# A change to a kernel

A Trainium2 kernel in raw Bass. Each change is traced through the code before it is run; then its result is given, and at the end why.

## The inputs

From the reference program:

~~~python
D_MODEL = 1024
BATCH = 1
SEQ = 512
DEPTH = 1
CHUNK = 64
QBLK = 128
A_QBLK = CHUNK
HEAD_DIM = 64
A_HEADS = 8
A_DIM = A_HEADS * HEAD_DIM
IDX_HEADS = 8
IDX_DIM = 64
TOPK_MAX = 256
B_HEADS = 8
B_DIM = B_HEADS * HEAD_DIM
C_HEADS = 4
C_HEAD_DIM = 128
C_DIM = C_HEADS * C_HEAD_DIM
N_MEM = 256
N_BRANCH = 3
D_FF = ((8 * D_MODEL // 3 + 255) // 256) * 256
REL_BUCKETS = 32
REL_MAX_DIST = 128
EPS = 1e-6
SPLIT_SIZES = (A_DIM, A_DIM, A_DIM, IDX_HEADS * IDX_DIM, IDX_DIM, IDX_HEADS,
               B_DIM, B_DIM, B_DIM, C_DIM, N_BRANCH * D_MODEL)
N_IN = sum(SPLIT_SIZES)
DEPTH_2 = 2
N_A = DEPTH_2 // 2
N_B = DEPTH_2 - N_A
PLE_DIM = 256
ROPE_THETA = 10000.0
A_HEADS_2 = 4
A_DQK = 128
A_DV = 256
A_QK = A_HEADS_2 * A_DQK
A_VW = A_HEADS_2 * A_DV
A_CONV = 4
A_CHUNK = 64
A_COLS = 2 * A_QK + 3 * A_VW + 2 * A_HEADS_2
B_KV_HEADS = 4
B_HD = 128
DILATED_GROUPS = ((128, 1), (512, 4), (2048, 16))
B_GROUPS = len(DILATED_GROUPS)
B_QW = B_GROUPS * B_KV_HEADS * B_HD
def setup_inputs(seed=0):
    out = dict(first_inputs(seed))
    for name, value in second_inputs(seed + 1).items():
        if name != "x":
            out[name + "_2"] = value
    return out
def setup_inputs(seed=0):
    import zlib
    import numpy as np
    out = dict(_drawn_inputs(seed))
    spreads = {}
    factors = {'b_gate': 8.0,
     'g_mem': 8.0,
     'g_mix_post': 3.319,
     'g_ffn_pre': 3.147,
     'g_ffn_post': 4.719,
     'hnorm_a_2': 3.598,
     'norm_kv_2': 8.0,
     'knorm_2': 8.0,
     'norm_b_2': 8.0,
     'qnorm_b_2': 8.0,
     'ple_norm_2': 7.307}
    for name, (base, spread) in spreads.items():
        noise = np.random.default_rng([zlib.crc32(name.encode()), seed]).standard_normal(out[name].shape)
        drawn = base * np.exp(spread * noise) if base else spread * noise
        out[name] = __import__('jax').numpy.asarray(drawn.astype(out[name].dtype))
    for name, factor in factors.items():
        out[name] = (out[name] * factor).astype(out[name].dtype)
    return out
~~~

## The kernel

This version passes the check below. Parts that the changes do not touch are left out, as marked.

~~~python
from contextlib import ExitStack
import math
import numpy as np
import concourse.bass as bass
from concourse import mybir
F32 = mybir.dt.float32
F32R = mybir.dt.float32r
ALU = mybir.AluOpType
ACT = mybir.ActivationFunctionType
AX_X = mybir.AxisListType.X
ds = bass.ds
P = 128
S = 512
# ... lines 14 to 23 left out
BUCKETS = 32
SPAN = 640
# ... lines 26 to 74 left out
SQ = {n: i for i, n in enumerate(["ident", "ntri", "nones", "bmask", "mmask", "adm"])}
TILE_AT = [0, 512, 1024, 896]
TILE_N = [512, 384, 256, 128]
PACK = 1280
ROW_AT = [0, 128, 384, 768]
def constants():
    p, f = np.arange(P)[:, None], np.arange(P)[None, :]
    sq = np.zeros((P, len(SQ), P), np.float32)
    sq[:, SQ["ident"]] = p == f
    sq[:, SQ["ntri"]] = -1.0 * (p >= f)
    sq[:, SQ["nones"]] = -1.0
    sq[:, SQ["bmask"]] = p < f
    sq[:, SQ["mmask"]] = np.where(p <= f, 0.0, NEG)
    sq[:, SQ["adm"]] = np.where((p < 64) & (f >= 64), FILL, 0.0)
    rel = (np.arange(SPAN) - 511).astype(np.int32)
    n = np.abs(rel)
    ratio = np.log(np.maximum(n, 1).astype(np.float32) / np.float32(8)) / np.float32(math.log(16)) * np.float32(8)
    large = np.minimum(8 + ratio.astype(np.float32).astype(np.int32), 15)
    bucket = np.where(rel > 0, 16, 0) + np.where(n < 8, n, large)
    onehot = (np.arange(BUCKETS)[:, None] == bucket[None, ::-1]).astype(np.float32)
    inv = np.float32(10000.0) ** (-np.arange(0, 128, 2, dtype=np.float32) / np.float32(128))
    ang = np.arange(S, dtype=np.float32)[:, None] * inv[None, :]
    rope = np.stack([np.cos(ang), np.sin(ang)], 1).astype(np.float32)
    q, k = p, np.arange(4 * P)[None, :] - 3 * P
    dil = np.zeros((P, 256 + 512 + 512), np.float32)
    dist = q - k
# ... lines 101 to 111 stand in the diff
LAG_T, LAG_OUT = 3, 4
BESIDE_C = [("iq", 0, 0, 5), ("iq", 1, 5, 8), ("aqk", 0, 13, 7)]
BESIDE_A = [("bqk", s, 8 * s, 8) for s in range(4)]
SCORE_STEPS = [6, 7, 8, 9, 10, 11, 14, 15, 16, 17, 18, 19]
IK_W = 72
def in_step(beside, step):
    return [(stage, s, b, k) for stage, s, first, steps in beside for b in range(2) for k in range(KD)
            if first + (KD * b + k) * steps // (2 * KD) == step]
def slabs_begun(beside, step):
    return [p[:2] for p in in_step(beside, step - 1) if p[2:] == (0, 0)]
def slabs_finished(beside, step):
    return [p[:2] for p in in_step(beside, step - 1) if p[2:] == (1, KD - 1)]
def score_pairs(step):
    return [(j, j // 3, 1 + j % 3) for j, at_step in enumerate(SCORE_STEPS) if at_step == step]
def score_bank(j):
    return 2 if j < 6 else 0
def word_of(u):
    return 4 * (u % 4)
def at(base, i, o, unroll=2):
    return base + o + unroll * i, (base + o) % 2, (base + o) // 2 + unroll // 2 * i
def over_slabs(eng, stage, body, first=0, count=None, unroll=2):
    n = COUNT[stage] - first if count is None else count
    full = n // unroll if n > unroll else 0
    if full:
        with eng.Fori(0, full) as i:
            for s in range(unroll):
                body(i, first + s, first + s + unroll * i)
    for s in range(full * unroll, n):
        body(0, first + s, first + s)
def build(nc, A):
    ctx = ExitStack()
    with ctx:
        _program(nc, A, ctx)
def _program(nc, A, ctx):
    SB0 = 16512
    ARENA = 115
    def place(name, kib, words, dtype=F32, parts=P):
        return nc.alloc_sbuf_tensor_at(name, [parts, words], dtype, offset=SB0 + int(kib * 1024))
    def arena(name, kib, words, dtype=F32, parts=P):
        return place(name, ARENA + kib, words, dtype, parts)
    def sem(name):
        return ctx.enter_context(nc.semaphore(name))
    resid = place("resid", 0, NT * D)
    R3 = resid[:].rearrange("p (t d) -> p t d", t=NT)
    raw = place("raw", 16, 2 * SLAB)
    w_hi = place("w_hi", 32, 2 * SLAB, F32R)
    w_lo = place("w_lo", 48, 2 * SLAB, F32R)
    h_hi = place("h_hi", 64, KD * S, F32R)
    h_lo = place("h_lo", 80, KD * S, F32R)
# ... lines 161 to 167 stand in the diff
    def small(name, words):
        t = place(name, SMALL[0], words)
        SMALL[0] += -(-words * 4 // 32) * 32 / 1024
        assert SMALL[0] <= ARENA
        return t
    NN = len(NORMS)
    sumsq = small("sumsq", NN * NT * 4)
    meansq = small("meansq", NN * NT)
    rstd = small("rstd", NN * NT)
    half_neg = small("half_neg", 16)
    iw = small("iw", NT * 8)
    negmax = small("negmax", 16)
    total = small("total", 16)
    inverse = small("inverse", 16)
    gate_bias = small("gate_bias", 2)
    a_col = small("a_col", 16)
    em_col = small("em_col", 16)
    den = small("den", 16)
    den_inv = small("den_inv", 16)
    head_ss = small("head_ss", 16)
    head_ms = small("head_ms", 16)
    head_rs = small("head_rs", 16)
    top8 = small("top8", 24)
    def const(name):
        return sq[:, SQ[name] * P:(SQ[name] + 1) * P]
    ROW = NT * D
# ... lines 194 to 212 left out
    sums_r = place("sums_r", 103.5, 2 * P, F32R)
    aqkT = arena("aqkT", 32, 8 * S)
    ya_hi, ya_lo = arena("ya_hi", 32, 4 * S, F32R), arena("ya_lo", 40, 4 * S, F32R)
    av = arena("av", 58, NT * HALF)
    onehot = arena("onehot", 54, SPAN, parts=BUCKETS)
    rel_sb = arena("rel_sb", 57, 8, parts=BUCKETS)
    bias_row = arena("bias_row", 60, SPAN, parts=8)
    bias = arena("bias", 66, 8 * S)
    offset = [arena(f"offset{a}", 53 + 2 * a, S) for a in range(2)]
    prob = [arena(f"prob{a}", 82 + 2 * a, S) for a in range(4)]
    probT = [place(f"probT{a}", 99.5 + 2 * a, S) for a in range(2)]
    merged_hi, merged_lo = arena("merged_hi", 48, KD * S, F32R), arena("merged_lo", 64, KD * S, F32R)
    gate = [arena(f"gate{a}", 80 + 2 * a, S) for a in range(2)]
    term, summed = arena("term", 84, S), arena("summed", 86, S)
    rows_out = arena("rows_out", 0, ROW)
    f_hi, f_lo = arena("f_hi", 0, NF * S, F32R), arena("f_lo", 44, NF * S, F32R)
    ff_sig, ff_prod = arena("ff_sig", 88, S), arena("ff_prod", 90, S)
    y_hi, y_lo = [ya_hi, yb_hi, yc_hi], [ya_lo, yb_lo, yc_lo]
    qk2T = arena("qk2T", 0, KD * S)
    V1W = 257
    v1 = arena("v1", 16, NT * 4 * V1W)
    o2, z2 = arena("o2", 33, ROW), arena("z2", 49, ROW)
    conv = [arena(f"conv{a}", 65 + 2 * a, S) for a in range(2)]
    convsig = [arena(f"convsig{a}", 69 + 2 * a, S) for a in range(2)]
    decay = [arena("decay0", 65, PACK), place("decay1", 80, PACK)]
# ... lines 238 to 243 stand in the diff
    pT_hi, pT_lo = place("pT_hi", 68, 2 * S, F32R), place("pT_lo", 72, 2 * S, F32R)
    hk_hi, hk_lo = arena("hk_hi", 0, KD * S, F32R), arena("hk_lo", 16, KD * S, F32R)
    xs_b = arena("xs_b", 48, ROW)
    k3, v3 = arena("k3", 40, NT * HALF), arena("v3", 32, NT * HALF)
    k3T, z3T = arena("k3T", 24, 4 * S), arena("z3T", 40, 4 * S)
    q3 = [arena(f"q3{g}", 48 + 8 * g, NT * HALF) for g in range(3)]
    q3T = arena("q3T", 0, 12 * S)
    rope_gc, rope_gs = arena("rope_gc", 72, NT * P), arena("rope_gs", 74, NT * P)
    rope_u = [arena("rope_u0", 76, HALF), arena("rope_u1", 82, HALF)]
    rope_sq = arena("rope_sq", 84, NT * HALF)
    p_rows2 = arena("p_rows2", 78, NT * 256)
    pT2_hi, pT2_lo = arena("pT2_hi", 48, 2 * S, F32R), arena("pT2_lo", 52, 2 * S, F32R)
    prob3 = [arena(f"prob3{a}", 64 + 6 * a, 3 * S) for a in range(4)]
    prob3T = [place(f"prob3T{a}", 80 + 2 * a, S) for a in range(2)]
    prob_y = place("prob_y", 84, S)
    y3_hi, y3_lo = place("y3_hi", 64, 4 * S, F32R), place("y3_lo", 72, 4 * S, F32R)
# ... lines 260 to 269 stand in the diff
    raw_init = sem("raw_init")
    t_done, t_hi, t_lo = sem("transposed"), sem("transposed_hi"), sem("transposed_lo")
    n_sq, n_ms, n_rs, n_xs = sem("norm_sumsq"), sem("norm_meansq"), sem("norm_rstd"), sem("norm_scaled")
    r_tile, r_cols, tile_done = sem("resid_tile_updated"), sem("resid_cols_updated"), sem("whole_tile_done")
    chain_v, chain_a = sem("vector_chain"), sem("scalar_chain")
    col_made, bias_mm, bias_row_made = sem("col_made"), sem("bias_mm"), sem("bias_row_made")
    x_mm, x_relu, x_acc = sem("index_mm"), sem("index_relu"), sem("index_acc")
    at_log, at_neg, at_exp, at_norm = sem("logits"), sem("logits_negated"), sem("exponents"), sem("probs")
    at_tr, at_trc, at_out, at_hi, at_lo = (sem(n) for n in ("probs_T", "probs_T_copied", "attn_out", "attn_hi", "attn_lo"))
    selected = sem("selected")
    sums_made, st_sl = sem("sums_constants"), sem("stick_sp_lo")
    at_y = sem("attn_bank_read")
    mask_made, offset_made = sem("masks_made"), sem("offset_made")
    st_z, st_ln, st_sp, st_r, st_a, st_am, st_pv, st_hi, st_lo = (sem(n) for n in (
        "stick_z", "stick_ln", "stick_sp", "stick_r", "stick_a", "stick_masked", "stick_pv", "stick_hi", "stick_lo"))
    cv, cv_sig = sem("conv_done"), sem("conv_sig")
    merge_step, ffn_step = sem("merge_step"), sem("ffn_step")
    lo_merged, lo_ffn, cv_mul = sem("merged_lo_made"), sem("ffn_lo_made"), sem("conv_first_silu")
    iw_T, iw_made = sem("index_weights_T"), sem("index_weights")
    m_abs, m_rows, m_colT, m_cols = (sem(n) for n in ("gate_rows_ln", "gate_rows", "gate_cols_T", "gate_cols"))
    m_s, m_e, m_em, m_w, m_out, m_h, m_ss, m_ms, m_rs, m_y = (sem(n) for n in (
        "mlstm_s", "mlstm_decay", "mlstm_masked", "mlstm_w", "mlstm_out", "mlstm_h", "mlstm_ss", "mlstm_ms", "mlstm_rs", "mlstm_y"))
    v1_ones = sem("v1_ones")
    rp_pow = sem("rope_k_pow")
    rp_sq, rp_ms, rp_rs, rp_done, rp_T, rp_Tc = (sem(n) for n in (
        "rope_squares", "rope_ms", "rope_rs", "rope_done", "rope_T", "rope_T_copied"))
    w_sum = sem("window_sums")
    iq_lo = sem("first_index_query_lo")
    seam_lo, rows_made = sem("seam_slab_lo_piece"), sem("projected_rows_gained")
    first_lo = sem("first_slabs_lo")
    out_done = sem("out_done")
# ... lines 301 to 310 left out
    def diagonals(buf):
        return [buf[:, 0:1024].rearrange("p (t c) -> p t c", t=2)[:, :, 0:P],
                buf[:, TILE_AT[3]:TILE_AT[3] + 2 * P].rearrange("p (t c) -> p t c", t=2)]
# ... lines 314 to 319 left out
    def _(sp):
        for t in range(2):
            sp.dma_start(mem_rows[:, t * D:(t + 1) * D], A["mem"][t * P:(t + 1) * P, :]).then_inc(ld_mem[t], 16)
        sp.dma_start(sq[:], A["c_sq"]).then_inc(ld_const, 16)
# ... lines 324 to 409 left out
    def _(pool):
# ... lines 411 to 515 left out
        for h in range(4):
            pool.wait_ge(m_e, h + 1)
            keep_causal(decay[h % 2], m_em, False)
# ... lines 519 to 557 left out
    def _(pe):
        def mm(out, lhsT, rhs, start, stop, **kw):
            return pe.matmul(out, lhsT, rhs, start=start, stop=stop, **kw)
        def mm3(out, l_hi, l_lo, r_hi, r_lo, start, stop):
            mm(out, l_hi, r_hi, start, False)
            mm(out, l_hi, r_lo, False, False)
            return mm(out, l_lo, r_hi, False, stop)
# ... lines 565 to 617 left out
        def gemm_T(stage, x_hi, x_lo, kt=KD, tok=S, first=0, count=None, after=None, whole=True):
# ... lines 619 to 630 left out
        def gemm_wide(stage, c, x_hi, x_lo, half, kt=KD, ready=None, bank_free=None, between=None, after_tile=None):
# ... lines 632 to 654 left out
        def gemm_rows(stage, x_hi, x_lo, kt=KD, tok=S, width=256, first=0, count=None, after=None, between=None, whole=True):
# ... lines 656 to 676 left out
        mm(banks[0:8, 2, 0:512], rel_sb[:], onehot[:, 0:512], True, True)
        mm(banks[0:8, 3, 0:SPAN - 512], rel_sb[:], onehot[:, 512:SPAN], True, True).then_inc(bias_mm, 1)
# ... lines 679 to 725 left out
        for step in range(16 + LAG_OUT):
            if step < 16:
                h, t = divmod(step, 4)
                attn_logits(U_C + step, lambda u: mm(banks[:, 4 + u % 2, 0:N_MEM], cqT[:, h * S + t * P:h * S + (t + 1) * P],
# ... lines 730 to 733 left out
            if step >= LAG_OUT:
# ... lines 735 to 741 left out
                for m in range(2):
                    ins = mm(banks[:, 7, t * P:(t + 1) * P], mv[:, m * HALF + h * P:m * HALF + (h + 1) * P],
# ... lines 744 to 750 left out
            for j, pair, t in score_pairs(step):
# ... lines 752 to 755 left out
                for b in range(2):
                    rows = slice(64 * b, 64 * b + 64)
                    mm(banks[:, score_bank(j) + b, 0:(t + 1) * P], iqT[rows, pair * S + t * P:pair * S + (t + 1) * P],
# ... lines 759 to 767 left out
        def pair_logits(n):
            pe.wait_ge(at_neg, U_A + n)
            for m in (n, n + 1):
# ... lines 771 to 773 left out
                mm(banks[:, 4 + m % 2, 0:w], aqkT[rows, (h // 2) * S + t * P:(h // 2) * S + (t + 1) * P],
                   aqkT[rows, (4 + h // 2) * S:(4 + h // 2) * S + w], True, True).then_inc(at_log, 1)
        def pair_outputs(n):
# ... lines 777 to 780 left out
            for kt in range(t + 1):
                for b in range(2):
                    h = 2 * pair + b
                    ins = mm(banks[64 * b:64 * b + 64, 7, t * P:(t + 1) * P], av[:, kt * HALF + h * 64:kt * HALF + (h + 1) * 64],
# ... lines 785 to 805 left out
        def stick_tiles(h):
            return [flat[:, stick_at(h) + TILE_AT[kt]:stick_at(h) + TILE_AT[kt] + TILE_N[kt]] for kt in range(NT)]
        def stick_z_mm(h, tiles):
            rows = slice(64 * (h % 2), 64 * (h % 2) + 64)
            for kt in tiles:
                ins = mm(stick_tiles(h)[kt], bqkT[rows, (4 + h // 2) * S + kt * P:(4 + h // 2) * S + (kt + 1) * P],
                         bqkT[rows, (h // 2) * S + kt * P:(h // 2 + 1) * S], kt != 3, False, skip_group_check=True)
            ins.then_inc(st_z, 1)
        def stick_sums(h, part, pairs):
            for jt, kt in pairs:
                off = (kt - jt) * P
                ins = mm(stick_tiles(h)[jt][:, off:], sums_r[:, 0:P] if jt == kt else sums_r[:, P:2 * P],
                         part[:, TILE_AT[kt]:TILE_AT[kt] + TILE_N[kt]], False, part is sp_lo and kt == NT - 1, skip_group_check=True)
            return ins
        def stick_pair(p):
# ... lines 821 to 823 left out
            for kt in range(NT):
                for b in range(2):
                    h = 2 * p + b
                    ins = mm(banks[64 * b:64 * b + 64, p % 2, kt * P:], bv[:, kt * HALF + h * 64:kt * HALF + (h + 1) * 64],
                             stick_a[h % 4][:, TILE_AT[kt]:TILE_AT[kt] + TILE_N[kt]], kt == 0, kt == NT - 1, skip_group_check=True)
# ... lines 829 to 942 left out
        by_halves("ffn", [(2 * slots[s], 2, ffn_weights(slots[s]), pieces_in("ffn_in", s, 3 * s + 1, in_turn)) for s in range(2)])
        body_ffn(0, 2, 2, pieces_in("ffn_in", 2, 7, [(0, 0), (0, 4), (1, 0), (1, 4)]))
        over_slabs(pe, "ffn_in", body_ffn, 3, NF - 3)
        gemm_whole("ffn_out", f_hi, f_lo, lambda k: pe.wait_ge(lo_ffn, k + 1))
        def gate_row_weights(w, b, k):
            return slot_of(w, BASE["gt2"] % 2)[:, k * P:(k + 1) * P]
        def qk_weights(w, b, k):
            return slot_of(w, BASE["qk2"] % 2)[:, k * 256 + b * P:k * 256 + (b + 1) * P]
        by_halves("a2", [(2 * (BASE["gt2"] % 2), 1, gate_row_weights, pieces_in("gt2", 0, 10, [(0, 0), (0, 4)])),
                         (2 * (BASE["qk2"] % 2), 2, qk_weights, pieces_in("qk2", 0, 11, [(0, 0), (0, 2), (0, 4), (0, 6)]))])
        qk_pieces = pieces_in("qk2", 1, 14, [(0, 0), (0, 2), (0, 4), (0, 6)])
        gemm_T("qk2", h_hi, h_lo, first=1, count=3, after=lambda k: qk_pieces(0, k), whole=False)
        gemm_wide("v2", 0, h_hi, h_lo, 1)
        wait_emptied(EV_A["v2"], EV_V["v2"])
        gemm_wide("v2", 1, h_hi, h_lo, 0)
        for c in range(2):
            wait_emptied(EV_A["v2"] + 2 * (c + 1), EV_V["v2"] + 2 * (c + 1))
            gemm_wide("o2", c, h_hi, h_lo, 1 - c)
        for c in range(2):
            pe.wait_ge(ev_a, EV_A["o2"] + 4 * (c + 1))
            gemm_wide("z2", c, h_hi, h_lo, 1 - c)
        pe.wait_ge(m_rows, 2)
        pe.wait_ge(ev_v, EV_V["z2"] + 4)
        for n, row in enumerate((a_row, em_row)):
            for t in range(NT):
                ins = pe.transpose(banks[:, 6, 16 * n + 4 * t:16 * n + 4 * t + 4], row[:, t * P:(t + 1) * P], const("ident")[0:4, 0:4])
# ... lines 969 to 981 stand in the diff
                    ins = mm(flat[:, TILE_AT[kt]:TILE_AT[kt] + TILE_N[kt]], qk2T[:, (4 + h) * S + kt * P:(4 + h) * S + (kt + 1) * P],
                             qk2T[:, h * S + kt * P:(h + 1) * S], kt != 3, kt in (0, 2, 3), skip_group_check=True)
                ins.then_inc(m_s, 1)
            if step >= 1:
                h = step - 1
                if step == 1:
                    pe.wait_ge(m_cols, 2)
                if step == 4:
                    pe.wait_ge(m_w, 4)
                    transposes("y2", rows_of(o2), 2)
                for t in range(NT):
                    if h:
                        pe.wait_ge(m_h, 4 * (h - 1) + t + 1)
                    for kt in range(t + 1):
                        off = TILE_AT[kt] + (t - kt) * P
                        ins = mm(banks[:, 4 + t, 0:V1W], wts[h % 2][:, off:off + P], v1[:, (4 * kt + h) * V1W:(4 * kt + h + 1) * V1W], kt == 0, kt == t)
                    ins.then_inc(m_out, 1)
                    if (step, t) == (4, 2):
                        transposes("y2", rows_of(o2), 2, first=2)
        def rest_of_y2():
            pe.wait_ge(m_h, 16)
            pe.wait_ge(ld_p, 16)
            transposes("p0", lambda t: p_rows[:, t * 256:(t + 1) * 256], 2)
            transposes("y2b", rows_of(o2), 4, first=4)
        gemm_wide("wout2", 0, y2_hi, y2_lo, 0, ready=lambda k: pe.wait_ge(t_lo, TR["y2" if k < 4 else "y2b"] + k + 1), between=rest_of_y2)
# ... lines 1007 to 1073 left out
        def d_logits(u):
            h, t = divmod(u - U_D, 4)
            n = (t + 1) * P
            for w in range(3):
                k0 = max(0, n - 256) if w == 0 else 0
                c0 = 256 if (w, t) == (0, 3) else 0
                ins = mm(banks[:, 3 * (u % 2) + w, c0:c0 + n - k0], q3T[:, (4 * w + h) * S + t * P:(4 * w + h) * S + (t + 1) * P],
                         k3T[:, h * S + k0:h * S + n], True, True)
            return ins
        for step in range(16 + LAG_OUT):
# ... lines 1084 to 1090 left out
            if step >= LAG_OUT:
# ... lines 1092 to 1096 left out
                for kt in range(t + 1):
                    ins = mm(banks[:, 7, t * P:(t + 1) * P], v3[:, kt * HALF + h * P:kt * HALF + (h + 1) * P],
# ... lines 1099 to 1115 left out
    def _(act):
# ... lines 1117 to 1122 left out
        act.dma_start(onehot[:], A["c_onehot"]).then_inc(ld_onehot, 16)
        links = [0]
        def link(ins):
            links[0] += 1
            ins.then_inc(chain_a, 1)
            act.wait_ge(chain_a, links[0])
# ... lines 1129 to 1203 left out
        def exponents(u, buf, n):
            act.wait_ge(at_neg, u + 1)
            act.activation(buf[:, 0:n], buf[:, 0:n], ACT.Exp, bias=negmax[:, word_of(u):word_of(u) + 1], scale=-1.0,
# ... lines 1207 to 1210 left out
                act.wait_ge(at_out, u - 1)
            act.activation(dst[:, 0:n], banks[:, 6, 0:n], ACT.Copy).then_inc(at_trc, 1)
        U_C, U_A, U_D = 0, 16, 48
        for t in range(2):
            act.wait_ge(ld_mem[t], 16)
            squares("mem", t, mem_rows[:, t * D:(t + 1) * D])
        act.wait_ge(slab_in[0], 32)
        act.activation(slot_of(w_hi, 0), slot_of(raw, 0), ACT.Copy).then_inc(hi_made, 1)
        act.wait_ge(col_made, 2)
        transposed_hi("mem", KD, V_GAIN["mem"], memT_hi, N_MEM)
        split_hi(0, "mk", 0)
        act.wait_ge(bias_row_made, 1)
        act.dma_start(scratch.ap(), bias_row[:]).then_inc(bias_out, 16)
        for t in range(NT):
            act.wait_ge(ld_x[t // 2], 16)
            squares("x", t, R3[:, t])
        each_slab("mk", to_T(mkT, N_MEM), split_first=False)
        split_hi(0, "mv", 0)
        act.wait_ge(slab_used, BASE["mv"] + 1)
        to_rows(mv, HALF, 2)(0, 0, 0, BASE["mv"] % 2)
        transposed_hi("x", 4, V_GAIN["x"], h_hi)
        split_hi(0, "mv", 1)
        transposed_hi("x", KD, V_GAIN["x"], h_hi, first=4)
        act.wait_ge(slab_used, BASE["mv"] + 2)
        to_rows(mv, HALF, 2)(0, 1, 1, (BASE["mv"] + 1) % 2)
# ... lines 1236 to 1242 stand in the diff
        def beside(slabs, step, empty):
            for stage, s in slabs_finished(slabs, step):
                act.wait_ge(slab_used, BASE[stage] + s + 1)
                empty[stage, s](0, s, s, (BASE[stage] + s) % 2)
            for stage, s in slabs_begun(slabs, step):
                split_hi(0, stage, s)
        def index_keys(i, s, j, slot):
            act.activation(ikT[0:64, :], banks[0:64, 2 * slot, :], ACT.Copy)
            act.activation(ikT[64:128, :], banks[0:64, 2 * slot, :], ACT.Copy).then_inc(ev_a, 1)
        def index_relus(step):
            for j, pair, t in score_pairs(step):
                act.wait_ge(x_mm, 2 * j + 2)
                if j >= 2:
                    act.wait_ge(x_acc, 2 * j - 2)
                for b in range(2):
                    at_ = 2 * (j % 2) + b
                    act.activation(relu[:, at_ * S:at_ * S + (t + 1) * P], banks[:, score_bank(j) + b, 0:(t + 1) * P], ACT.Relu,
                                   scale=0.125).then_inc(x_relu, 1)
        each_slab("ik", index_keys)
        empty_c = {("iq", 0): to_T(iqT), ("iq", 1): to_T(iqT), ("aqk", 0): to_T(aqkT, scale=0.125)}
        for step in range(16 + LAG_OUT):
            index_relus(step - 1)
            if 0 <= step - LAG_T < 16:
                u = U_C + step - LAG_T
                copy_probs(u, probT[u % 2], N_MEM)
# ... lines 1268 to 1301 left out
        for step in range(8 + 2):
            if step < 8:
# ... lines 1304 to 1311 left out
                for n, c in enumerate((LATER, FIRST)):
                    act.wait_ge(chain_a, made[n])
                    made[n] = chained(act.activation(e[:, c], e[:, c], ACT.Exp, scale=-1.0))
# ... lines 1315 to 1317 left out
            if 1 <= step <= 8:
                h = step - 1
                for n, c in enumerate((LATER, FIRST)):
                    act.wait_ge(st_r, 2 * h + n + 1)
                    act.activation(stick_a[h % 4][:, c], flat[:, stick_at(h) + c.start:stick_at(h) + c.stop], ACT.Exp).then_inc(st_a, 1)
# ... lines 1323 to 1333 left out
        act.dma_start(dil[:], A["c_dil"]).then_inc(ld_late, 16)
# ... lines 1335 to 1379 left out
        act.dma_start(gain_row[:], A["g_ffn_post"].partition_broadcast(P)).then_inc(ld_gain, 16)
# ... lines 1381 to 1390 left out
        each_slab("ffn_out", None, 0, COUNT["ffn_out"] - 1)
        projection_squares("ffn_out", "fpost", "a2", "a2", lambda: split_hi(0, "ffn_out", COUNT["ffn_out"] - 1), lambda: split_hi(0, "gt2", 0))
        act.wait_ge(ev_v, EV_V["gt2"])
        act.dma_start(gain_row[:, 0:P], A["knorm_2"].partition_broadcast(P)).then_inc(ld_gain, 16)
        act.dma_start(gain_row[:, P:2 * P], A["qnorm_b_2"].partition_broadcast(P)).then_inc(ld_gain, 16)
        def conv_sigmoid(i, s, j, slot):
            act.wait_ge(cv, 2 * j + 1)
            act.activation(convsig[0][:], conv[0][:], ACT.Sigmoid).then_inc(cv_sig, 1)
            act.wait_ge(cv, 2 * j + 2)
            act.activation(convsig[1][:], conv[1][:], ACT.Sigmoid).then_inc(ev_a, 1)
        act.wait_ge(slab_used, BASE["qk2"])
        split_hi(0, "qk2", 0)
        act.wait_ge(m_rows, 1)
        link(act.activation(nf_row[:], f_row[:], ACT.Abs))
        link(act.activation(nf_row[:], nf_row[:], ACT.Exp, scale=-1.0))
        act.activation(nf_row[:], nf_row[:], ACT.Ln, bias=1.0).then_inc(m_abs, 1)
        for s in range(COUNT["qk2"]):
            if s + 1 < COUNT["qk2"]:
                split_hi(0, "qk2", s + 1)
            else:
                split_hi(0, "v2", 0)
            conv_sigmoid(0, s, s, (BASE["qk2"] + s) % 2)
        rows_v = v1[:].rearrange("p (t h c) -> p t h c", t=NT, h=4)
        for c in range(2):
            split_group("v2", c, c > 0)
            for t in (0, 2):
# ... lines 1417 to 1425 stand in the diff
        act.wait_ge(slab_used, BASE["wout2"])
        load_p(0)
        act.wait_ge(m_cols, 1)
        act.activation(em_col[:], em_col[:], ACT.Exp).then_inc(m_cols, 1)
# ... lines 1430 to 1440 stand in the diff
                    split_hi(0, "wout2", 0)
            if step >= 2:
                h = step - 2
                if h:
                    act.wait_ge(m_ss, h)
                for t in range(NT):
                    act.wait_ge(m_h, 4 * h + t + 1)
                    ins = act.activation(junk[:, 256 * t:256 * t + 256], o2[:, t * D + h * 256:t * D + (h + 1) * 256], ACT.Square,
                                         accum_out=head_ss[:, 4 * h + t:4 * h + t + 1])
                    if (step, t) == (5, 2):
                        transposed_hi("y2", 4, V_HEAD, y2_hi, first=2)
                ins.then_inc(m_ss, 1)
            if step == 4:
                transposed_hi("y2", 2, V_HEAD, y2_hi)
        act.wait_ge(m_ss, 4)
        transposed_hi("p0", 2, None, pT_hi)
        transposed_hi("y2b", KD, V_HEAD, y2_hi, first=4)
        def gated_addition(out_stage, g_name, gate_stage, plain_stage, cols_before, next_norm):
            for c in range(2):
                split_group(out_stage, c, False)
                for t in range(NT):
                    act.wait_ge(ev_v, EV_V[out_stage] + 4 * c + t + 1)
                    square_columns(g_name, c, t)
            split_hi(0, plain_stage, 0)
            for t in range(NT):
                wait_tile(act, plain_stage, t)
# ... lines 1467 to 1543 left out
        for step in range(16 + LAG_OUT):
# ... lines 1545 to 1547 left out
            if step < 16:
# ... lines 1549 to 1555 left out
                act.activation(packed, packed, ACT.Exp, bias=negmax[:, least:least + 1], scale=-1.0,
# ... lines 1557 to 1559 left out
    def _(dve):
        links = [0]
        def link(ins):
            links[0] += 1
            ins.then_inc(chain_v, 1)
            dve.wait_ge(chain_v, links[0])
# ... lines 1566 to 1589 left out
        def mean_squares(norm, tiles=NT, first=0):
# ... lines 1591 to 1595 left out
            link(dve.tensor_reduce(meansq[:, c], pieces, AX_X, ALU.add))
# ... lines 1597 to 1619 left out
        def normalise(u, buf, n):
            dve.wait_ge(at_exp, u + 1)
            b = word_of(u)
            link(dve.reciprocal(inverse[:, b:b + 1], total[:, b:b + 1]))
# ... lines 1624 to 1693 left out
        link(ins)
# ... lines 1695 to 1739 left out
        dve.tensor_copy(sums_r[:], sq[:, SQ["ntri"] * P:(SQ["ntri"] + 2) * P]).then_inc(sums_made, 1)
        for step in range(8 + 2):
            for n, c in enumerate((LATER, FIRST)) if step < 8 else ():
# ... lines 1743 to 1746 left out
                link(dve.scalar_tensor_tensor(out=sp_raw[:, c], in0=flat[:, at_z + c.start:at_z + c.stop], scalar=0.0,
                                              in1=stick_a[step % 4][:, c], op0=ALU.max, op1=ALU.add))
                if n == 0:
                    d = sp_raw[:, TILE_AT[1]:TILE_AT[1] + P]
                    dve.tensor_tensor(d, d, const("bmask"), ALU.mult)
                    d = sp_raw[:, TILE_AT[3]:TILE_AT[3] + 2 * P].rearrange("p (t c) -> p t c", t=2)
                    link(dve.tensor_tensor(d, d, const("bmask").unsqueeze(1).broadcast_to([P, 2, P]), ALU.mult))
                else:
                    d = sp_raw[:, 0:P]
                    link(dve.tensor_tensor(d, d, const("bmask"), ALU.mult))
# ... lines 1757 to 1855 left out
        dve.tensor_scalar(f_row[:], f_row[:], gate_bias[0:4, 1:2], None, ALU.add).then_inc(m_rows, 1)
        for s in range(COUNT["qk2"]):
            slot = (BASE["qk2"] + s) % 2
            dve.wait_ge(slab_used, BASE["qk2"] + s + 1)
            for b in range(2):
                f, bank, acc = 2 * s + b, banks[:, 2 * slot + b, :], conv[b]
                tap = lambda j: col[:, V_CONV + KD * j + f:V_CONV + KD * j + f + 1]
                link(dve.tensor_scalar(acc[:], bank, tap(3), None, ALU.mult))
                for d in (1, 2, 3):
                    ins = dve.scalar_tensor_tensor(out=acc[:, d:], in0=bank[:, 0:S - d], scalar=tap(3 - d), in1=acc[:, d:],
                                                   op0=ALU.mult, op1=ALU.add)
                    if d < 3:
                        link(ins)
# ... lines 1869 to 1874 left out
                    dve.wait_ge(ev_a, EV_A["qk2"] + s + 1)
                dve.scalar_tensor_tensor(out=qk2T[:, f * S:(f + 1) * S], in0=conv[b][:], scalar=1.0 if f < 4 else 128.0 ** -0.5,
                                         in1=convsig[b][:], op0=ALU.mult, op1=ALU.mult).then_inc(ev_v if b else cv_mul, 1)
            dve.wait_ge(cv_mul, s + 1)
            dve.wait_ge(ev_v, EV_V["qk2"] + s + 1)
        dve.wait_ge(m_abs, 1)
        link(dve.tensor_scalar(f_row[:], f_row[:], -1.0, 0.0, ALU.mult, ALU.max))
        link(dve.tensor_tensor(nf_row[:], f_row[:], nf_row[:], ALU.add))
        link(dve.tensor_tensor_scan(f_row[:], nf_row[:], nf_row[:], 0.0, ALU.add, ALU.max))
        link(dve.tensor_tensor(a_row[:], i_row[:], f_row[:], ALU.add))
        link(dve.tensor_tensor_scan(m_row[:], a_row[:], a_row[:], 0.0, ALU.max, ALU.max))
        dve.tensor_tensor(em_row[:], f_row[:], m_row[:], ALU.subtract).then_inc(m_rows, 1)
        rows_v = v1[:].rearrange("p (t h c) -> p t h c", t=NT, h=4)
        for c in range(2):
            for t in (1, 3):
                wait_tile(dve, "v2", t, c)
                dve.tensor_copy(rows_v[:, t, 2 * c:2 * c + 2, 0:256], banks[:, 4 * (1 - c) + t, :].rearrange("p (h c) -> p h c", h=2)).then_inc(ev_v, 1)
        for c in range(2):
            for t in range(NT):
                dve.wait_ge(ev_a, EV_A["z2"] + 4 * c + t + 1)
                part = z2[:, t * D + 512 * c:t * D + 512 * c + 512]
                dve.tensor_tensor(part, banks[:, 4 * (1 - c) + t, :], part, ALU.mult).then_inc(ev_v, 1)
        dve.wait_ge(m_colT, 1)
        dve.tensor_copy(em_col[:], banks[:, 6, 16:32])
        dve.tensor_copy(a_col[:], banks[:, 6, 0:16]).then_inc(m_cols, 1)
        for step in range(4 + 2):
# ... lines 1901 to 1907 stand in the diff
            if step >= 2:
                h = step - 2
                dve.wait_ge(m_ss, h + 1)
                c = slice(4 * h, 4 * h + 4)
                dve.tensor_scalar(head_ms[:, c], head_ss[:, c], 1.0 / 256, EPS, ALU.mult, ALU.add).then_inc(m_ms, 1)
            if step == 4:
# ... lines 1914 to 1926 stand in the diff
                        transposed_lo("y2", 4, V_HEAD, y2_hi, y2_lo, first=2)
            if step >= 2:
                h = step - 2
                dve.wait_ge(m_rs, h + 1)
                for t in range(NT):
                    c = slice(t * D + h * 256, t * D + (h + 1) * 256)
                    ins = dve.scalar_tensor_tensor(out=o2[:, c], in0=o2[:, c], scalar=head_rs[:, 4 * h + t:4 * h + t + 1], in1=z2[:, c],
                                                   op0=ALU.mult, op1=ALU.mult)
                ins.then_inc(m_y, 1)
        transposed_lo("p0", 2, None, pT_hi, pT_lo)
        transposed_lo("y2b", KD, V_HEAD, y2_hi, y2_lo, first=4)
        def gated_addition(out_stage, g_name, gate_stage, plain_stage):
            for c in range(2):
                for t in range(NT):
                    part = R3[:, t, 512 * c:512 * c + 512]
                    wait_tile(dve, out_stage, t, c)
                    dve.tensor_tensor(part, banks[:, 4 * c + t, :], part, ALU.add).then_inc(ev_v, 1)
            dve.wait_ge(ev_v, EV_V[plain_stage])
            scaled_rows(g_name, mean_squares(g_name), resid, xs)
            for t in range(NT):
                wait_tile(dve, plain_stage, t)
                dve.tensor_copy(ple_proj[:, t * D + 512:(t + 1) * D], banks[:, 2 * t + 1, :]).then_inc(ev_v, 1)
            transposed_lo(g_name, KD, V_GAIN[g_name], h_hi, h_lo)
            dve.wait_ge(ev_v, EV_V[plain_stage] + 4)
            gates, proj = (b[:].rearrange("p (t d) -> p t d", t=NT) for b in (ple_gate, ple_proj))
            for j in range(2 * NT):
# ... lines 1953 to 1956 left out
                link(dve.tensor_tensor(gates[:, t, c], gates[:, t, c], proj[:, t, c], ALU.mult))
# ... lines 1958 to 1963 left out
        def rope_tables(gain):
            cos_sin = rope[:].rearrange("p (t s c) -> p t s c", t=NT, s=2)
            gains = gain_row[:, gain:gain + P].rearrange("p (s c) -> p s c", s=2)
            gc, gs = (b[:].rearrange("p (t s c) -> p t s c", t=NT, s=2) for b in (rope_gc, rope_gs))
            for half in range(2):
                cos, sin = cos_sin[:, :, 0, :], cos_sin[:, :, 1, :]
                own, other = (gains[:, s, :].unsqueeze(1).broadcast_to([P, NT, 64]) for s in (half, 1 - half))
                dve.tensor_tensor(gc[:, :, half, :], cos, own, ALU.mult)
                ins = dve.scalar_tensor_tensor(out=gs[:, :, half, :], in0=sin, scalar=1.0 if half else -1.0, in1=other,
                                               op0=ALU.mult, op1=ALU.mult)
            link(ins)
        def rope_rows(group):
            dst = k3 if group == 0 else q3[group - 1]
            half = 0 if group == 0 else (group + 1) % 2
            for t in range(NT):
                bank, turned = banks[:, 4 * half + t, :], rope_u[t % 2]
                x = bank.rearrange("p (h c) -> p h c", h=4)
                u = turned[:].rearrange("p (h c) -> p h c", h=4)
                gc = rope_gc[:, t * P:(t + 1) * P].unsqueeze(1).broadcast_to([P, 4, P])
                gs = [rope_gs[:, t * P + 64 * k:t * P + 64 * k + 64].unsqueeze(1).broadcast_to([P, 4, 64]) for k in range(2)]
                dve.wait_ge(rp_sq, 4 * group + t + 1)
                dve.tensor_tensor(u[:, :, 0:64], x[:, :, 64:128], gs[0], ALU.mult)
                link(dve.tensor_tensor(u[:, :, 64:128], x[:, :, 0:64], gs[1], ALU.mult))
                link(dve.tensor_tensor(x, x, gc, ALU.mult))
                dve.tensor_tensor(dst[:, t * HALF:(t + 1) * HALF], bank, turned[:], ALU.add).then_inc(ev_v, 1)
                ins = dve.tensor_reduce(head_ss[:, 4 * t:4 * t + 4], rope_sq[:, t * HALF:(t + 1) * HALF].rearrange("p (h c) -> p h c", h=4),
                                        AX_X, ALU.add)
# ... lines 1991 to 1997 stand in the diff
        rope_tables(P)
        transposed_lo("b3", KD, V_GAIN["b3"], h_hi, h_lo)
        for t in (1, 3):
            wait_tile(dve, "kv3", t, 1)
            dve.tensor_scalar(v3[:, t * HALF:(t + 1) * HALF], banks[:, 4 + t, :], root_of("kv3", t), None, ALU.mult).then_inc(ev_v, 1)
        rope_rows(1)
        rope_rows(2)
        transposed_lo("p1", 2, None, pT2_hi, pT2_lo)
        rope_rows(3)
        for s in range(COUNT["z3"]):
            dve.wait_ge(ev_a, EV_A["z3"] + s + 1)
            part = z3T[:, 2 * s * S:2 * (s + 1) * S]
            dve.tensor_tensor(part, flat[:, 2048 + 1024 * s:3072 + 1024 * s], part, ALU.mult).then_inc(ev_v, 1)
        dve.wait_ge(rp_Tc, 16)
        for step in range(16 + LAG_OUT):
            if step < 16:
                u, t = U_D + step, step % 4
                n = (t + 1) * P
                n0 = min(n, 256)
                b = word_of(u)
                dve.wait_ge(at_log, u + 1)
                dve.wait_ge(at_tr, u - 3)
                buf, b0 = prob3[u % 4], 3 * (u % 2)
                if t == 3:
                    parts = [(buf[:, 256:256 + 1280], flat[:, b0 * 512 + 256:b0 * 512 + 1536], dil[:])]
                elif t == 2:
                    parts = [(buf[:, S - 256:S], banks[:, b0, 0:256], dil[:, 0:256]),
                             (buf[:, S:S + 2 * n].rearrange("p (w c) -> p w c", w=2), banks[:, b0 + 1:b0 + 3, 0:n],
                              dil[:, 256:].rearrange("p (w c) -> p w c", w=2)[:, :, S - n:S])]
                else:
                    parts = [(buf[:, S - n:S + 2 * n].rearrange("p (w c) -> p w c", w=3), banks[:, b0:b0 + 3, 0:n],
                              dil[:].rearrange("p (w c) -> p w c", w=5)[:, 0:5:2, 256 - n:256])]
                for i, (packed, logits, mask) in enumerate(parts):
# ... lines 2031 to 2033 left out
                    if i < len(parts) - 1:
                        link(ins)
                ins.then_inc(at_neg, 1)
            if 2 <= step <= 17:
# ... lines 2038 to 2041 left out
                link(dve.reciprocal(inverse[:, b:b + 1], total[:, b:b + 1]))
                dve.wait_ge(w_sum, 2 * (step - 1))
                dve.tensor_scalar(buf[:, S:S + n], buf[:, S:S + n], inverse[:, b:b + 1], None, ALU.mult).then_inc(at_norm, 1)
            if (step - LAG_OUT) % 4 == 3 and step >= LAG_OUT:
# ... lines 2046 to 2050 left out
                link(dve.tensor_copy(hi, y))
# ... lines 2052 to 2061 left out
def kernel(**inputs):
# ... lines 2063 to 2069 left out
    for name in _INS:
        a = _np.asarray(inputs[name])
        a = a.reshape(a.shape[1:]) if name in _FLAT else a
        if name == "p_2":
            a = a.reshape(a.shape[0], a.shape[2], a.shape[3])
        laid_out[name] = _np.ascontiguousarray(a)
    laid_out.update(constants())
    for name, a in laid_out.items():
        arrays[f"in_{name}"] = a
        aps[name] = nc.dram_tensor(f"in_{name}", a.shape, _mybir.dt.from_np(a.dtype), kind="ExternalInput").ap()
    out = nc.dram_tensor("out", (1, S, D), _mybir.dt.float32, kind="ExternalOutput").ap()
# ... lines 2081 to 2084 left out
~~~

## The check

Each version is built for the chip and then run in the instruction-level simulator with its race detector on. The run must end, and the outputs must be finite and agree with the reference within bounds. A version can fail by a data race, a semaphore race, a deadlock, NaN or inf, wrong values, a read of memory that it has not written, or a refusal by the build. The simulator fills memory that was never written with NaN and refuses most reads of bytes that still belong to an earlier tile.

## Change 1, to the kernel above

~~~diff
--- before.py
+++ after.py
@@ -101,11 +101,7 @@
     dil[:, 0:256] = np.where((dist >= 0) & (dist <= 128), 0.0, NEG)[:, 256:]
     for i, r in ((0, 4), (1, 16)):
         dil[:, 256 + 512 * i:768 + 512 * i] = np.where((dist >= 0) & (dist % r == 0), 0.0, NEG)
-    pick = np.zeros((4, 4, P), np.float32)
-    for h in range(4):
-        pick[h, h] = 1.0
-    return {"c_sq": sq.reshape(P, -1), "c_onehot": onehot, "c_rope": rope, "c_dil": dil,
-            "c_pick": pick.reshape(4, -1)}
+    return {"c_sq": sq.reshape(P, -1), "c_onehot": onehot, "c_rope": rope, "c_dil": dil}
 def head_and_tile(n):
     return 2 * (n // 8) + n % 2, n % 8 // 2
 N_VEC = 12
@@ -161,7 +157,6 @@
     sq = place("sq", 96, len(SQ) * P)
     dil = place("dil", 99.5, 1280)
     rope = place("rope", 104.5, NT * 128)
-    pick = place("pick", 106.5, 4 * P)
     gain_row = place("gain_row", 108.5, D)
     col = place("col", 112.5, V_ROWS)
     SMALL = [113.0]
@@ -238,6 +233,7 @@
     wts = [arena("wts0", 70, PACK), place("wts1", 85, PACK)]
     rows4 = [arena(n, 75 + 2 * i, S, parts=4) for i, n in enumerate(["i_row", "f_row", "nf_row", "a_row", "m_row", "em_row"])]
     i_row, f_row, nf_row, a_row, m_row, em_row = rows4
+    m_all = [arena(f"m_all{h}", (75, 77, 79, 87)[h], S) for h in range(4)]
     y2_hi, y2_lo = arena("y2_hi", 0, KD * S, F32R), arena("y2_lo", 65, KD * S, F32R)
     ple_proj, ple_gate = arena("ple_proj", 33, ROW), arena("ple_gate", 49, ROW)
     p_rows = place("p_rows", 64, NT * 256)
@@ -260,10 +256,12 @@
     banks = ctx.enter_context(nc.psum_tensor("banks", [P, 8, 512], F32))
     flat = banks[:].rearrange("p b n -> p (b n)")
     scratch = nc.dram_tensor("bias_scratch", (8, SPAN), F32, kind="Internal")
+    row_scratch = nc.dram_tensor("row_scratch", (4, S), F32, kind="Internal")
     ld_vec, ld_const = sem("ld_vec"), sem("ld_const")
     ld_x, ld_mem = [sem("ld_x0"), sem("ld_x1")], [sem("ld_mem0"), sem("ld_mem1")]
     ld_onehot, bias_out, ld_bias, ld_gain, ld_p = (sem(n) for n in ("ld_onehot", "bias_out", "ld_bias", "ld_gain", "ld_p"))
     ld_gates, ld_late = sem("ld_gates"), sem("ld_late")
+    row_out, row_in = sem("stabiliser_row_out"), sem("stabiliser_rows_in")
     slab_in = [sem("slab_in0"), sem("slab_in1")]
     hi_made, lo_made, slab_used = sem("hi_made"), sem("lo_made"), sem("slab_used")
     ev_a, ev_v = sem("emptied_by_scalar"), sem("emptied_by_vector")
@@ -969,13 +967,9 @@
         ins.then_inc(m_colT, 1)
         pe.wait_ge(ev_a, EV_A["wout2"])
         pe.wait_ge(ev_v, EV_V["wout2"])
-        pe.wait_ge(ld_late, 48)
         for step in range(4 + 1):
             if step < 4:
                 h = step
-                if h:
-                    pe.wait_ge(m_e, h)
-                mm(banks[:, 3, :], pick[0:4, h * P:(h + 1) * P], m_row[:], True, True).then_inc(m_s, 1)
                 if h:
                     pe.wait_ge(m_w, h)
                 for kt in range(NT):
@@ -1236,7 +1230,6 @@
         split_hi(0, "cq", 0)
         each_slab("cq", to_T(cqT), split_first=False)
         act.dma_start(rope[:].rearrange("p (t c) -> p t c", t=NT), A["c_rope"].rearrange("(t p) b c -> p t (b c)", p=P)).then_inc(ld_late, 16)
-        act.dma_start(pick[0:4, :], A["c_pick"]).then_inc(ld_late, 16)
         act.dma_start(gain_row[:], A["g_mix_post"].partition_broadcast(P)).then_inc(ld_gain, 16)
         for b in range(2):
             act.dma_start(gate_bias[0:4, b:b + 1], A["b_gate_a_2"][4 * b:4 * b + 4].rearrange("(h o) -> h o", o=1)).then_inc(ld_gates, 16)
@@ -1417,9 +1410,14 @@
                 wait_tile(act, "v2", t, c)
                 act.activation(rows_v[:, t, 2 * c:2 * c + 2, 0:256], banks[:, 4 * (1 - c) + t, :].rearrange("p (h c) -> p h c", h=2),
                                ACT.Copy).then_inc(ev_a, 1)
+        act.wait_ge(m_rows, 2)
+        act.dma_start(row_scratch.ap(), m_row[:]).then_inc(row_out, 16)
         for c in range(2):
             split_group("o2", c)
             sigmoid_group("o2", c, 1 - c, o2)
+        act.wait_ge(row_out, 16)
+        for h in range(4):
+            act.dma_start(m_all[h][:], row_scratch.ap()[h].partition_broadcast(P)).then_inc(row_in, 16)
         for c in range(2):
             split_group("z2", c)
             sigmoid_group("z2", c, 1 - c, z2)
@@ -1430,11 +1428,12 @@
         for step in range(4 + 2):
             if step < 4:
                 h = step
-                act.wait_ge(m_s, 2 * h + 1)
+                if h == 0:
+                    act.wait_ge(row_in, 64)
                 if h >= 2:
                     act.wait_ge(m_w, h - 1)
                 for kt in range(NT):
-                    ins = act.activation(decay[h % 2][:, TILE_AT[kt]:TILE_AT[kt] + TILE_N[kt]], banks[:, 3, kt * P:], ACT.Exp,
+                    ins = act.activation(decay[h % 2][:, TILE_AT[kt]:TILE_AT[kt] + TILE_N[kt]], m_all[h][:, kt * P:], ACT.Exp,
                                          bias=a_col[:, 4 * kt + h:4 * kt + h + 1], scale=-1.0)
                 ins.then_inc(m_e, 1)
                 if step == 0:
@@ -1901,7 +1900,7 @@
             if step < 4:
                 h = step
                 dve.wait_ge(m_em, h + 1)
-                dve.wait_ge(m_s, 2 * h + 2)
+                dve.wait_ge(m_s, h + 1)
                 if h >= 2:
                     dve.wait_ge(m_out, 4 * (h - 1))
                 dve.tensor_tensor(wts[h % 2][:], flat[:, 0:PACK], decay[h % 2][:], ALU.mult).then_inc(m_w, 1)
@@ -1914,13 +1913,15 @@
                 transposed_lo("y2", 2, V_HEAD, y2_hi, y2_lo)
             if 1 <= step <= 4:
                 h = step - 1
+                dve.wait_ge(m_out, 4 * h + 4)
+                sums = banks[:, 4:8, 256:257]
+                den_h, em_h, inv_h = (x[:].rearrange("p (t h) -> p t h", h=4)[:, :, h:h + 1] for x in (den, em_col, den_inv))
+                link(dve.scalar_tensor_tensor(out=den_h, in0=sums, scalar=-1.0, in1=em_h, op0=ALU.mult, op1=ALU.max))
+                link(dve.tensor_tensor(den_h, sums, den_h, ALU.max))
+                link(dve.reciprocal(inv_h, den_h))
                 for t in range(NT):
                     i4 = slice(4 * t + h, 4 * t + h + 1)
                     y = o2[:, t * D + h * 256:t * D + (h + 1) * 256]
-                    dve.wait_ge(m_out, 4 * h + t + 1)
-                    link(dve.tensor_scalar(den[:, i4], banks[:, 4 + t, 256:257], -1.0, em_col[:, i4], ALU.mult, ALU.max))
-                    link(dve.tensor_tensor(den[:, i4], banks[:, 4 + t, 256:257], den[:, i4], ALU.max))
-                    link(dve.reciprocal(den_inv[:, i4], den[:, i4]))
                     dve.scalar_tensor_tensor(out=y, in0=banks[:, 4 + t, 0:256], scalar=den_inv[:, i4], in1=y, op0=ALU.mult,
                                              op1=ALU.mult).then_inc(m_h, 1)
                     if (step, t) == (4, 2):
@@ -1991,7 +1992,7 @@
             link(ins)
             dve.tensor_scalar(head_ms[:, 0:16], head_ss[:, 0:16], 1.0 / P, EPS, ALU.mult, ALU.add).then_inc(rp_ms, 1)
         dve.wait_ge(ld_gain, 64)
-        dve.wait_ge(ld_late, 48)
+        dve.wait_ge(ld_late, 32)
         rope_tables(0)
         rope_rows(0)
         dve.wait_ge(ev_v, EV_V["kv3"] + 4)
~~~

### Trace

1. The diff, hunk by hunk.
- `constants()` drops `c_pick`.
- The `pick` buffer (place 106.5) goes.
- `m_all` is added: four [P, 512] buffers at arena 75, 77, 79 and 87.
- DRAM `row_scratch` (4, 512) and semaphores `row_out` and `row_in` are added.
- PE loses the `ld_late` wait, the `pick` matmul into bank 3 with its `m_s` increment, and the `m_e` wait.
- ACT loses the `c_pick` load.
- ACT gains a store of `m_row` and four broadcast loads.
- The ACT decay loop waits on `row_in` 64 and reads `m_all[h]`.
- DVE waits `m_s` h + 1.
- DVE denominators become three [P, 4, 1] ops after `m_out` 4h + 4.
- The DVE wait on `ld_late` falls from 48 to 32.

2. `ld_late`. The increments were 16 (rope), 16 (pick) and 16 (`dil`), so 48. Now rope and `dil` give 32, and `dve.wait_ge(ld_late, 32)` needs exactly both. The removed PE wait guarded only `pick`, whose matmul is gone. No printed line still names 48 or `c_pick`.

3. Placement of `m_all`. Each is 512 × 4 = 2048 bytes. `m_all0` covers arena 75-77 (`i_row`), `m_all1` 77-79 (`f_row`), `m_all2` 79-81 (`nf_row`) and `m_all3` 87-89. `a_row` 81-83, `m_row` 83-85 and `em_row` 85-87 stay clear. `wts0` is arena 70-75. `wts1` and `decay1` are made by `place` at 85 and 80, not by `arena`, so neither touches `m_all3`. `o2` covers 33-49, `z2` 49-65 and `decay0` 65-70. Earlier tenants include `f_lo` (44-88) and `ff_sig` (88-90), both of the finished FFN.

4. Do the broadcast loads overwrite rows still read? `i_row` is last read by the linked add into `a_row`, `nf_row` by the linked scan, and `f_row` by `dve.tensor_tensor(em_row[:], f_row[:], m_row[:], ALU.subtract).then_inc(m_rows, 1)`. ACT executes `act.wait_ge(m_rows, 2)` first. The ACT work on `nf_row` precedes `m_abs`, on which DVE waits before those ops. PE transposes only `a_row` and `em_row`, which are not overwritten. Closed.

5. DRAM round trip. `m_row` is complete before its reader: its scan is linked. The store gives `row_out` 16, and ACT waits for 16 before issuing any broadcast. The Trainium skill's DMA page says a full count means all data landed, and that a dependent DMA needs exactly this wait. The four loads share `row_in`, and ACT waits for 64, the whole total; no intermediate value is used, so increments cannot stand in for each other. `row_scratch.ap()[h].partition_broadcast(P)` is a 512-long row repeated over 128 partitions, matching `[P, 512]`; a source may repeat.

6. Can the new ACT waits block? DVE needs `cv_sig`/`ev_a` from the qk2 sigmoids and `m_abs` before `m_rows` 2. ACT issues all of those before its new wait. DVE's copies for v2 come after `m_rows` 2, and need only PE. PE needs no ACT work issued after this wait to finish v2. No cycle appears.

7. Removed order through `m_s`. ACT's first write into `decay0` covers `conv` and `convsig`, whose last DVE reads precede `dve.wait_ge(ev_v, EV_V["qk2"] + s + 1)` and so `m_rows` 2. `decay1` covers `h_lo`, read by PE up to z2. ACT has `act.wait_ge(m_cols, 1)`, DVE's increment follows `m_colT`, and PE raises that after z2. `a_col` is complete with `m_cols` 1. Reuse for h = 2 and h = 3 keeps `act.wait_ge(m_w, h - 1)`: 1 and 2. Pool still waits `m_e` h + 1, and DVE `m_em` h + 1, before the multiply.

8. `m_s` counts. PE now increments once per head after the four score tiles: 1, 2, 3, 4. DVE waits 1, 2, 3, 4. PE overwrites flat 0:1280 (banks 0 to 2) for h = 1 only after `m_w` 1, and for h = 3 after `m_w` 3. Bank 3 loses its writer and reader together. The removed `pe.wait_ge(m_e, h)` protected only bank 3.

9. Decay values. For kt = 0 the input is columns 0:512, for kt = 1 it is 128:512 (384), and for kt = 3 it is 384:512 (128), matching `TILE_N`. `m_all[h]` holds row h of `m_row` on every partition, which the selector matmul gave. `exp(a_col - m)` is unchanged.

10. Denominators. `sums = banks[:, 4:8, 256:257]` is [P, 4, 1]. The three small tensors view 16 words as (t, h = 4), column h, so element t is word 4t + h, the same as `i4`. The formula stays max(s, max(-s, em)), then reciprocal. Each op has at most one PSUM tensor input and each is linked. `em_col` is ready because PE took `m_cols` 2 before any `m_out`.

11. Does waiting for all four tiles make a cycle with PE? For h = 0 PE waits on no `m_h`, so `m_out` reaches 4. For h = 1, PE tile t needs `m_h` t + 1, all issued in DVE step 1. For h = 3 it needs 9 to 12, from DVE step 3. Between t = 2 and t = 3 PE issues `transposes("y2", rows_of(o2), 2, first=2)`. Could these await a DVE action now behind `m_out` 16? The rows of head 1 are finished in DVE step 3 (`m_y` 2), and `transposed_lo("y2", 2, ...)` comes before the new wait in step 4. ACT's matching `transposed_hi` ends its step 4 and needs `m_h` only to 12. The evacuation of pieces 2 and 3 follows `m_h` 15 in DVE, and ACT's step 5 performs its half at t = 2 with `m_h` 15. The inner waits of `transposes` are left out, but nothing printed needs those later pieces first.

12. Bank conflicts and later overwrites. DVE reads banks 4 to 7 only after all four `m_out`. PE's next write to bank 4 needs `m_h` 4h + 1, after the linked denominator reads. `y2_lo` (65-81) later overlays `m_all0` to `m_all2`; its DVE writes follow `m_em` 4, hence `m_e` 4, hence every ACT read. `m_all3` must survive until step 3, while ACT squares write `junk` from step 2; the placement of `junk` is left out, and no printed buffer live then touches 87-89.

13. Weighing. No fault was found in counts, lifetimes or shapes. The riskiest new access is the broadcast into the old row buffers, closed by `act.wait_ge(m_rows, 2)` together with `act.wait_ge(row_out, 16)`; the reads are closed by `act.wait_ge(row_in, 64)`. The residual risk is the unprinted tenancy of arena 87-89. The forecast is a pass.

Verdict before the run: it passes the check (chance of passing: 83 in 100).

### Result

The version failed with a data race.

~~~text
RaceCondition: Single-core race (core 0)
READ(m_all3_155) without proper synchronization with prior op WRITE(junk_77) which is Activation instruction #514, but this READ is only synchronized with Activation instructions through #509.
Prior Instruction I-9308 : ACT Activation wait:S[mlstm_h]>=1 out=[dt.float32@junk_77_set:[[1024, 128], [1, 256]], dt.float32@head_ss_73_set:[[16, 128], [1, 1]]] in=[dt.float32@o2_136_set:[[4096, 128], [1, 256]], 0, 1, 0] func=ActivationFunctionType.Square 
Current Instruction I-9316 : ACT Activation wait:S[mlstm_w]>=2 out=[dt.float32@decay1_143_set:[[1280, 128], [1, 512]]] in=[dt.float32@m_all3_155_set:[[512, 128], [1, 512]], dt.float32@a_col_69_set+3:[[16, 128], [1, 1]], -1, 0] func=ActivationFunctionType.Exp 
~~~

## Trying a fix

The message pairs I-9308, ACT's `Square` into `junk` columns 0:256 (`m_h` at least 1: head 0, step 2), with I-9316, the step 3 `Exp` that reads `m_all3` and writes `decay1` (`m_w` at least 2). Both tensors hold the same bytes, so head 3's row, loaded before the loop, is overwritten before its only use. The change's tuple `(75, 77, 79, 87)` set this off: the unprinted `junk` reaches into arena 87-89. A wait would only order the damage, so `m_all3` needs 2 KiB free of `junk`. Arena 83-85 (`m_row`) supplies them: the scan and the subtract into `em_row` precede `m_rows` 2, the store's read ends with `row_out` 16, and the PE reader is gone. The other three rows sit at 75-81, which the four `junk` KiB that touch 87-89 cannot reach.

~~~diff
--- before.py
+++ after.py
@@ -234,5 +234,5 @@
     rows4 = [arena(n, 75 + 2 * i, S, parts=4) for i, n in enumerate(["i_row", "f_row", "nf_row", "a_row", "m_row", "em_row"])]
     i_row, f_row, nf_row, a_row, m_row, em_row = rows4
-    m_all = [arena(f"m_all{h}", (75, 77, 79, 87)[h], S) for h in range(4)]
+    m_all = [arena(f"m_all{h}", (75, 77, 79, 83)[h], S) for h in range(4)]
     y2_hi, y2_lo = arena("y2_hi", 0, KD * S, F32R), arena("y2_lo", 65, KD * S, F32R)
     ple_proj, ple_gate = arena("ple_proj", 33, ROW), arena("ple_gate", 49, ROW)
~~~

The old kernel kept `m_row` at arena 83-85 alive until the selector product of head 3, so no left-out buffer likely writes there during the loop. ACT issues the broadcasts after `m_rows` 2 and `row_out` 16, so no reader of `m_row` remains. No count or space total changes. The remaining risks are partitions 4 to 127 of those bytes, which `m_row` never used, and a second fault in the denominators or transposes that the race hid. A pass is likely. Chance of passing: 88 in 100.

The patched version passed the check.

The run confirms that moving `m_all3` alone lets the version pass; the patched version was not run on a chip. The two tensors share some bytes rather than all: `junk` has 4 KiB in each partition and `m_all3` has 2 KiB, and the printed lines do not give the exact start of `junk`. The patch cures the fault: head 3's row stays whole until its `Exp`, and no wait is added. No part of the change is given up. The 2 KiB at 106.5 that `pick` left free would be another place. The forecast's tenancy of arena 83-85 rested in part on left-out lines, and said so.

## Why change 1 failed

Order and placement are two questions. The message shows that program order on ACT is not counted as synchronization between a write and a later read of the same bytes. A wait between them would settle the order only, because a row that is loaded before the loop must keep its bytes through every trip that precedes its use.

Before the change no printed tensor kept a value in these bytes through the loop: PE made each head's row afresh in bank 3 from `m_row`, and ACT read it there after `m_s`. `m_row` itself lay at arena 83-85, clear of the squares' scratch.

A chip would be harmed: in the order of the code the square's output replaces part of the row before head 3 reads it, so that head's decay would be wrong (not run).

The trace in hindsight. Step 12 fell short in its last clause, which holds for the printed buffers but does not show that the row survives. It named the right hazard, the squares into `junk` from step 2 before the head 3 read in step 3, but went on from the left-out placement to the printed buffers alone, and step 13 kept the hazard as a residual risk. The forecast of a pass in step 13 was wrong. A row loaded into bytes whose tenants are unknown called for a place that printed lines show free: the bytes of `pick`, which the change itself had emptied, or those of `m_row` once stored.

Steps 5, 8 and 10 on the DRAM round trip, the `m_s` counts and the denominators agree with the patched version passing.

To carry over. When a change loads several buffers up front for a later loop, compare each one's byte range with everything written between its load and its last use, scratch outputs and double-buffered results included, and read for each buffer whether its offset is from `place` or `arena`. Where a scratch buffer's placement is not known, choose bytes that the code shows to be free over that time, such as those that the change itself sets free.
